# A change to a kernel

A Trainium2 kernel in raw Bass for eight cores. Each change is traced through the code before it is run; then its result is given, and at the end why.

## The inputs

From the reference program:

~~~python
D_MODEL = 1024
BATCH = 16
SEQ = 4096
DEPTH = 4
N_META = 16
HEAD_DIM = 64
N_Q_HEADS = D_MODEL // HEAD_DIM
N_KV_HEADS = N_Q_HEADS // 4
GQA_GROUP = N_Q_HEADS // N_KV_HEADS
QKV_WIDTH = (N_Q_HEADS + 2 * N_KV_HEADS) * HEAD_DIM
WINDOW = 128
BLOCK = WINDOW
ROPE_THETA = 10000.0
LRU_WIDTH = D_MODEL
LRU_BLOCKS = 4
LRU_BLOCK_W = LRU_WIDTH // LRU_BLOCKS
CONV_W = 4
LRU_C = 8.0
D_FF = 256 * (-(-(8 * D_MODEL) // (3 * 256)))
N_ATTN_LAYERS = (DEPTH + 1) // 2
N_LRU_LAYERS = DEPTH // 2
ALPHA = (2.0 * DEPTH) ** 0.25
BETA = (8.0 * DEPTH) ** -0.25
LN_EPS = 1e-5
kernel_name = 'hybrid_swa_sink_rglru_deepnorm_meta'
def setup_inputs(seed: int = 0) -> dict:
    key = jax.random.key(seed)
    ks = jax.random.split(key, 20)
    D = D_MODEL
    NA, NL = N_ATTN_LAYERS, N_LRU_LAYERS
    nrm = jax.random.normal
    x = nrm(ks[0], (BATCH, SEQ, D), jnp.float32)
    meta_tokens = nrm(ks[1], (N_META, D), jnp.float32)
    attn_w_qkv = nrm(ks[2], (NA, D, QKV_WIDTH), jnp.float32) * D ** -0.5
    attn_sinks = nrm(ks[3], (NA, N_Q_HEADS), jnp.float32)
    attn_w_o = nrm(ks[4], (NA, N_Q_HEADS * HEAD_DIM, D), jnp.float32) * (N_Q_HEADS * HEAD_DIM) ** -0.5 * BETA
    lru_w_in = nrm(ks[5], (NL, D, 2 * LRU_WIDTH), jnp.float32) * D ** -0.5
    lru_conv_w = nrm(ks[6], (NL, CONV_W, LRU_WIDTH), jnp.float32) * CONV_W ** -0.5
    lru_conv_b = 0.01 * nrm(ks[7], (NL, LRU_WIDTH), jnp.float32)
    lru_w_a = nrm(ks[8], (NL, LRU_BLOCKS, LRU_BLOCK_W, LRU_BLOCK_W), jnp.float32) * LRU_BLOCK_W ** -0.5
    lru_b_a = 0.01 * nrm(ks[9], (NL, LRU_BLOCKS, LRU_BLOCK_W), jnp.float32)
    lru_w_i = nrm(ks[10], (NL, LRU_BLOCKS, LRU_BLOCK_W, LRU_BLOCK_W), jnp.float32) * LRU_BLOCK_W ** -0.5
    lru_b_i = 0.01 * nrm(ks[11], (NL, LRU_BLOCKS, LRU_BLOCK_W), jnp.float32)
    a_c = jax.random.uniform(ks[12], (NL, LRU_WIDTH), jnp.float32, minval=0.9, maxval=0.999)
    a0 = a_c ** (1.0 / LRU_C)
    lru_lambda = jnp.log(a0) - jnp.log1p(-a0)
    lru_w_out = nrm(ks[13], (NL, LRU_WIDTH, D), jnp.float32) * LRU_WIDTH ** -0.5 * BETA
    ffn_w_gate_up = nrm(ks[14], (DEPTH, D, 2 * D_FF), jnp.float32) * D ** -0.5
    ffn_w_down = nrm(ks[15], (DEPTH, D_FF, D), jnp.float32) * D_FF ** -0.5 * BETA
    ln_mix_g = 1.0 + 0.05 * nrm(ks[16], (DEPTH, D), jnp.float32)
    ln_mix_b = 0.05 * nrm(ks[17], (DEPTH, D), jnp.float32)
    ln_ffn_g = 1.0 + 0.05 * nrm(ks[18], (DEPTH, D), jnp.float32)
    ln_ffn_b = 0.05 * nrm(ks[19], (DEPTH, D), jnp.float32)
    return {'x': x, 'meta_tokens': meta_tokens,
            'attn_w_qkv': attn_w_qkv, 'attn_sinks': attn_sinks, 'attn_w_o': attn_w_o,
            'lru_w_in': lru_w_in, 'lru_conv_w': lru_conv_w, 'lru_conv_b': lru_conv_b,
            'lru_w_a': lru_w_a, 'lru_b_a': lru_b_a, 'lru_w_i': lru_w_i, 'lru_b_i': lru_b_i,
            'lru_lambda': lru_lambda, 'lru_w_out': lru_w_out,
            'ffn_w_gate_up': ffn_w_gate_up, 'ffn_w_down': ffn_w_down,
            'ln_mix_g': ln_mix_g, 'ln_mix_b': ln_mix_b, 'ln_ffn_g': ln_ffn_g, 'ln_ffn_b': ln_ffn_b}
~~~

## The kernel

This version passes the check below. Parts that the changes do not touch are left out, as marked.

~~~python
import numpy as np
from contextlib import ExitStack
import concourse.bass as bass
import concourse.mybir as mybir
from concourse.bass_utils import run_bass_kernel_spmd
F32 = mybir.dt.float32
BF16 = mybir.dt.bfloat16
AF = mybir.ActivationFunctionType
ALU = mybir.AluOpType
TNAME = {AF.Tanh: "Tanh", AF.Exp: "Exp", AF.Ln: "Ln", AF.Sqrt: "Sqrt", AF.Gelu_apprx_tanh: "Gelu"}
D = 1024
KC = 8
DFF = 2816
FC = 22
HC = 11
NMETA = 16
DEPTH = 4
NLAY = 4
ALPHA = (2.0 * DEPTH) ** 0.25
EPS = 1e-5
OFF = 4
M0 = OFF
R0 = OFF + NMETA
CH = 512
NB = CH // 128
W = R0 + CH
SLOT = 2048
ORDER = [0, 4, 1, 5, 2, 6, 3, 7, 8, 12, 9, 13, 10, 14, 11, 15]
class Res:
    __slots__ = ("w", "r", "psum", "tw", "te", "tr")
    def __init__(self, psum=False):
        self.w = None
        self.r = {}
        self.psum = psum
        self.tw = 0.0
        self.te = ""
        self.tr = {}
class Eng:
    def __init__(self, name, eng, sem):
        self.name, self.eng, self.sem, self.cnt, self.seen = name, eng, sem, 0, {}
        self.t = 0.0
        self.busy = 0.0
class DSem:
    def __init__(self, key, sem):
        self.key, self.sem, self.cnt = key, sem, 0
def units(c0, c1):
# ... lines 47 to 54 left out
class Buf:
    def __init__(self, t, nk):
        self.t = t
        self.res = [[Res() for _ in range(NB + 1)] for _ in range(nk)]
    def rs(self, k, c0, c1):
        return [self.res[k][u] for u in units(c0, c1)]
    def rsk(self, ks, c0, c1):
        return [self.res[k][u] for k in ks for u in units(c0, c1)]
TABS = {"Tanh": (0, 11), "Exp": (0, 6), "Ln": (5, 6), "Sqrt": (3,), "Gelu": (11,)}
LAT = 0.07
MODEL = []
WIN = 72
class Atom:
    __slots__ = ("en", "items", "preds", "succ", "done", "idx", "filler", "mark", "bank")
    def __init__(self, en, idx, filler):
        self.en, self.idx, self.filler = en, idx, filler
        self.items, self.preds, self.succ = [], set(), []
        self.done, self.mark, self.bank = False, None, None
class Flow:
    def __init__(self, gen):
        self.gen, self.pending, self.lw, self.lr = gen, [], {}, {}
        self.open, self.idx, self.filler = None, 0, False
        self.block, self.ended = None, False
    def new(self, en):
        at = Atom(en, self.idx, self.filler)
        self.idx += 1
        self.pending.append(at)
        return at
    def add(self, at, item):
        at.items.append(item)
        reads, writes = item[1], item[2]
# ... lines 86 to 107 left out
class Sched:
    def __init__(self, nc, es):
        self.nc = nc
        self.es = es
        self.E = {}
        for n, a in [("pe", nc.tensor), ("act", nc.scalar), ("dve", nc.vector), ("pool", nc.gpsimd), ("sp", nc.sync)]:
            self.E[n] = Eng(n, a, es.enter_context(nc.semaphore("s_" + n)))
        self.nds = 0
        self.cur = None
        self.tab = -1
        self.dmat = 0.0
        self.turn = {}
    def dsem(self):
        self.nds += 1
        return DSem("d%d" % self.nds, self.es.enter_context(self.nc.semaphore("d%d" % self.nds)))
# ... lines 123 to 155 left out
    def op(self, en, fn, reads=(), writes=(), inc=True, dur=0.7, tab=None, bank=None, glue=False):
        item = (fn, reads, writes, inc, dur, tab, None)
        f = self.cur
        if f is None:
            at = Atom(en, 0, False)
            at.items.append(item)
            self.commit(at)
            return
        at = f.open
        if not (en == "pe" and at is not None and (glue or (at.bank == bank and len(at.items) < 4))):
            at = f.new(en)
            at.bank = bank
        f.open = at if en == "pe" else None
        f.add(at, item)
    def dma(self, qn, ds, parts, reads=(), writes=(), kb=256):
        item = (parts, reads, writes, True, kb, None, ds)
        f = self.cur
        if f is None:
            at = Atom(qn, 0, False)
            at.items.append(item)
            self.commit(at)
            return
        f.open = None
        f.add(f.new(qn), item)
# ... lines 180 to 209 left out
        for fn, reads, writes, inc, dur, tab, ds in at.items:
# ... lines 211 to 223 left out
        for i, (fn, reads, writes, inc, dur, tab, ds) in enumerate(at.items):
# ... lines 225 to 257 left out
        at.done = True
        for x in at.succ:
            x.preds.discard(at)
    def fill(self, f):
        while not f.ended and len(f.pending) < WIN:
            if f.block is not None:
                if self.turn.get(f.block[0], 0) < f.block[1]:
                    return
                f.block = None
            self.cur = f
            try:
                v = next(f.gen)
            except StopIteration:
                f.ended = True
                v = None
            if v is not None:
                if v[0] == "acquire":
                    f.block = (v[1], v[2])
                elif v[0] == "release":
                    self.marker(v[1])
                    f.filler = False
                else:
                    f.filler = v[1]
            f.open = None
            self.cur = None
    def run(self, flows):
        while True:
            best = None
            marked = False
            for f in flows:
                self.fill(f)
                f.pending = [a for a in f.pending if not a.done]
                for at in f.pending:
                    if at.preds:
                        continue
                    if at.mark is not None:
                        self.commit(at)
                        marked = True
                        break
                    t = self.estimate(at)
                    if best is None or t < best[0] - 1e-6:
                        best = (t, at)
            if marked:
                continue
            if best is None:
                assert all(f.ended and not f.pending for f in flows)
                return
            self.commit(best[1])
class Ring:
    def __init__(self, S, slots, scr, scr_r):
        self.S, self.slots, self.scr, self.scr_r = S, slots, scr, scr_r
        self.seq = []
        self.issued = 0
        self.used = 0
    def _issue(self):
        pid, cols, src, cast = self.seq[self.issued]
        t, r, ld, st, cd = self.slots[self.issued % len(self.slots)]
# ... lines 315 to 323 left out
        pid, cols, src, cast = self.seq[self.used]
        t, r, ld, st, cd = self.slots[self.used % n]
# ... lines 326 to 329 left out
def split(U, first):
    n = (U * 128 + NMETA + CH - 1) // CH
    sizes = [U // n] * n
    order = list(range(1, n, 2)) + list(range((n - 1) // 2 * 2, -1, -2)) if first else (
        list(range(0, n, 2)) + list(range(n // 2 * 2 - 1, 0, -2)))
    for i in order[:U % n]:
        sizes[i] += 1
    return [(sum(sizes[:i]), sizes[i]) for i in range(n)]
class Stream:
    def place(self, c, block):
        self.u0, self.nu = block
        self.meta = self.s == 0 and c == 0
        self.c0 = M0 if self.meta else R0
        self.c1 = R0 + 128 * self.nu
        self.p0 = 0 if self.meta else NMETA + 128 * self.u0
    def __init__(self, s, h, hb, banks):
        self.s, self.h, self.hb, self.banks, self.bi = s, h, hb, banks, 0
    def bank(self, lo=0, hi=4):
        self.bi += 1
        return self.banks[lo + self.bi % (hi - lo)]
def build(NSEQ, SEQ, layers):
    T = NMETA + SEQ
    nc = bass.Bass("TRN2", target_bir_lowering=False, dynamic_dma_scratch_size=4096)
    dt = lambda name, shape: nc.dram_tensor(name, shape, F32, kind="ExternalInput").ap()
    hin = dt("hin", [NSEQ, D, T])
    hout = nc.dram_tensor("hout", [NSEQ, D, T], F32, kind="ExternalOutput").ap()
# ... lines 356 to 367 left out
    def flat(ap, cols):
        return lambda t: [(t[:, 0:cols], ap)]
    npc = [0]
    def number(pieces):
        out = []
        for cols, src in pieces:
            out.append((npc[0], cols, src))
            npc[0] += 1
        return out
    ffn_pieces, mix_pieces = [], []
# ... lines 378 to 388 left out
        ffn_pieces.append(number([(2048, flat(wgu_d[l, jj], 2048)) for jj in range(FC)] +
                                 [(HC * 128, flat(wdn_d[l, m, hh], HC * 128)) for m in range(KC) for hh in range(2)]))
    scr = nc.dram_tensor("wscr", [npc[0], 128, SLOT], BF16, kind="Internal").ap()
    scr_r = [Res() for _ in range(npc[0])]
    with ExitStack() as es:
        S = Sched(nc, es)
        sb = lambda name, shape, d=F32: es.enter_context(nc.sbuf_tensor(name, shape, d))
        banks = [(es.enter_context(nc.psum_tensor("ps%d" % i, [128, 512], F32)), Res(True), i) for i in range(8)]
        streams = []
        for s in range(NSEQ):
            streams.append(Stream(s, Buf(sb("h%d" % s, [128, KC, W]), KC), Buf(sb("hb%d" % s, [128, KC, W], BF16), KC),
                                  banks[4 * s:4 * s + 4]))
        actf_b = Buf(sb("actf", [128, FC, W], BF16), FC)
        actm = Buf(sb("actm", [128, 16, W], BF16), 16)
        fring = Ring(S, [(sb("wf%d" % i, [128, SLOT], BF16), Res(), S.dsem(), S.dsem(), S.dsem()) for i in range(5)], scr, scr_r)
        mring = Ring(S, [(sb("wm%d" % i, [128, SLOT], BF16), Res(), S.dsem(), S.dsem(), S.dsem()) for i in range(3)], scr, scr_r)
        prm = sb("prm_s", [128, 272])
        prm_r = Res()
        cst = sb("cst_s", [128, 1536], BF16)
        cst_r = Res()
        ident = cst[:, 0:128]
        perm = cst[:, 128:256]
        onesD = cst[:, 256:384]
# ... lines 412 to 415 left out
        drv_r = Res()
        sgt = sb("sgt", [128, 2, 512])
        sgt_r = [Res() for _ in range(2)]
        lnz = sb("lnz", [128, 2 * NSEQ, 512])
        lnz_r = [Res() for _ in range(2 * NSEQ)]
        lnst = sb("lnst", [128, 2, 512])
        lnst_r = [Res(), Res()]
        lnsq = sb("lnsq", [128, 4, 512], BF16)
        lnsq_r = [Res() for _ in range(4)]
        xbr = sb("xbr", [128, 4, 512], BF16)
        xbr_r = [Res() for _ in range(4)]
# ... lines 427 to 432 left out
        hst = sb("hst", [128, NSEQ, 2, KC])
        hst_r = [[[Res() for _ in range(KC)] for _ in range(2)] for _ in range(NSEQ)]
        chist = sb("chist", [128, NSEQ, 2, KC, 4], BF16)
        chist_r = [[Res() for _ in range(2)] for _ in range(NSEQ)]
        dg = sb("dg", [128, 4, 1024], BF16)
        dg_r = [Res() for _ in range(32)]
        arena = sb("arena", [128, 12288])
        aprev = [[]]
        def ares(acur, c0, c1):
            r = Res()
            for a0, a1, o in aprev[0]:
                if a0 < c1 and a1 > c0:
                    for t in list(o.r.values()) + ([o.w] if o.w is not None else []):
                        x = r.r.get(t[0])
                        if x is None or x[2] < t[2]:
                            r.r[t[0]] = t
                    for k, v in list(o.tr.items()) + [(o.te, o.tw)]:
                        r.tr[k] = max(r.tr.get(k, 0.0), v)
            acur.append((c0, c1, r))
            return r
        ld_ds = [[S.dsem() for _ in range(KC)] for _ in range(NSEQ)]
        st_ds = [[S.dsem() for _ in range(KC)] for _ in range(NSEQ)]
        c_ds = S.dsem()
        c2_ds = S.dsem()
        rp_ds = S.dsem()
        lnc = [0] * NSEQ
        lnk = [0] * NSEQ
        def free(ap):
            n = 1
            for x in list(ap.shape)[1:]:
                n *= x
            return n
        def mm(bk, p0, p1, n, lhsT, rhs, start, stop, reads, inc=None, glue=False, dur=None):
            S.op("pe", lambda e: e.matmul(bk[0][p0:p1, 0:n], lhsT, rhs, start=start, stop=stop),
                 reads=reads, writes=[bk[1]], inc=(stop if inc is None else inc),
                 dur=max(n / 2400.0, 0.105) if dur is None else dur, bank=bk[2], glue=glue)
        def actf(out, in_, func, reads, writes, bias=None, scale=None):
            kw = {}
            d = 0.2 + free(out) * 0.00076
            if bias is not None:
                kw["bias"] = bias
                d += 0.0 if isinstance(bias, float) else 0.1
            if scale is not None:
                kw["scale"] = scale
                d += 0.0 if isinstance(scale, float) else 0.1
            tab = TNAME.get(func)
            S.op("act", lambda e: e.activation(out, in_, func, **kw), reads=reads, writes=writes, dur=d, tab=tab)
        def tt(out, a, b, op, reads, writes, eng="dve", rate=0.00122):
            S.op(eng, lambda e: e.tensor_tensor(out, a, b, op), reads=reads, writes=writes,
                 dur=0.07 + free(out) * (rate if eng == "dve" else 0.00245))
        def stt(out, a, sc, b, op0, op1, reads, writes):
            S.op("dve", lambda e: e.scalar_tensor_tensor(out, a, sc, b, op0, op1), reads=reads, writes=writes,
                 dur=0.07 + free(out) * 0.00122)
        def tsc(out, a, s1, s2, op0, op1, reads, writes, eng="dve"):
            if op1 is None:
                S.op(eng, lambda e: e.tensor_scalar(out, a, s1, None, op0), reads=reads, writes=writes,
                     dur=0.12 + free(out) * 0.00122)
            else:
                S.op(eng, lambda e: e.tensor_scalar(out, a, s1, s2, op0, op1), reads=reads, writes=writes,
                     dur=0.12 + free(out) * 0.00127)
        def cpy(out, a, reads, writes):
            S.op("dve", lambda e: e.tensor_copy(out, a), reads=reads, writes=writes, dur=0.07 + free(out) * 0.00122)
        def pcol(i):
            return prm[:, i:i + 1]
        S.dma("sp", c_ds, [(prm[:], prm_d)], writes=[prm_r])
# ... lines 498 to 518 left out
        class Stats:
            def __init__(self, st):
                self.st = st
                self.bm, self.be = st.banks[0], st.banks[1]
                self.q = []
                self.i = 0
            def produced(self, m):
                h = self.st.h
                c0, c1 = self.st.c0, self.st.c1
                n = c1 - c0
                sl = 2 * self.st.s + lnc[self.st.s] % 2
                lnc[self.st.s] += 1
                hr = h.rs(m, c0, c1)
                actf(xbr[:, sl, 0:n], h.t[:, m, c0:c1], AF.Copy, hr, [xbr_r[sl]])
                actf(lnsq[:, sl, 0:n], h.t[:, m, c0:c1], AF.Square, hr, [lnsq_r[sl]])
                self.q.append(sl)
            def flush(self, keep):
                while len(self.q) > keep:
                    sl = self.q.pop(0)
                    i = self.i
                    self.i = i + 1
                    n = self.st.c1 - self.st.c0
                    mm(self.bm, 0, 128, n, onesD, xbr[:, sl, 0:n], i == 0, i == KC - 1, [xbr_r[sl], cst_r], inc=True)
                    mm(self.be, 0, 128, n, onesD, lnsq[:, sl, 0:n], i == 0, i == KC - 1, [lnsq_r[sl], cst_r], inc=True)
        def ln_s2(q, bm, be, n, eps):
            actf(lnst[:, q, 0:n], bm[0][:, 0:n], AF.Square, [bm[1]], [lnst_r[q]])
            tt(lnst[:, q, 0:n], be[0][:, 0:n], lnst[:, q, 0:n], ALU.subtract, [be[1], lnst_r[q]], [lnst_r[q]])
            actf(lnst[:, q, 0:n], lnst[:, q, 0:n], AF.Ln, [lnst_r[q]], [lnst_r[q]], bias=eps)
            actf(be[0][:, 0:n], lnst[:, q, 0:n], AF.Exp, [lnst_r[q]], [be[1]], scale=-0.5)
        def ln_s3(st, c0, c1, bm, br, gi, bi, k, want_hb):
            h, hb = st.h, st.hb
            n = c1 - c0
# ... lines 551 to 559 left out
            tsc(h.t[:, k, c0:c1], lnz[:, q, 0:n], pcol(gi + k), pcol(bi + k), ALU.mult, ALU.add,
                [lnz_r[q], prm_r], hr, eng="pool")
        def ln_tail(st, gi, bi, eps, want_hb=True):
            bm, be = st.banks[0], st.banks[1]
            ln_s2(st.s, bm, be, st.c1 - st.c0, eps)
            yield None
            for k in range(KC):
                ln_s3(st, st.c0, st.c1, bm, be, gi, bi, k, want_hb)
                yield None
        def ffn(st, l):
            h, hb = st.h, st.hb
            subs = [(st.c0, st.c1)]
            for j in range(FC):
                t, r = fring.next()
                wg = t[:, 0:1024].rearrange("p (k n) -> p k n", k=KC)
                wu = t[:, 1024:2048].rearrange("p (k n) -> p k n", k=KC)
                for (c0, c1) in subs:
                    n = c1 - c0
                    bg, bu = st.bank(), st.bank()
                    for k in range(KC):
                        mm(bg, 0, 128, n, wg[:, k, :], hb.t[:, k, c0:c1], k == 0, k == KC - 1, [r] + hb.rs(k, c0, c1))
                    q = j % 2
                    actf(sgt[:, q, 0:n], bg[0][:, 0:n], AF.Tanh, [bg[1]], [sgt_r[q]], scale=0.5)
                    stt(sgt[:, q, 0:n], sgt[:, q, 0:n], 1.0, bg[0][:, 0:n], ALU.add, ALU.mult,
                        [sgt_r[q], bg[1]], [sgt_r[q]])
                    yield None
                    for k in range(KC):
                        mm(bu, 0, 128, n, wu[:, k, :], hb.t[:, k, c0:c1], k == 0, k == KC - 1, [r] + hb.rs(k, c0, c1))
                    tt(actf_b.t[:, j, c0:c1], sgt[:, q, 0:n], bu[0][:, 0:n], ALU.mult, [sgt_r[q], bu[1]],
                       actf_b.rs(j, c0, c1))
                    yield None
            acc = Stats(st)
            for m in range(KC):
                bks = {}
                for hh in range(2):
                    t, r = fring.next()
                    wd = t[:, 0:HC * 128].rearrange("p (j n) -> p j n", j=HC)
                    for (c0, c1) in subs:
                        n = c1 - c0
                        if hh == 0:
                            bks[c0] = st.bank(2, 4)
                        bk = bks[c0]
                        for jj in range(HC):
                            j = hh * HC + jj
                            mm(bk, 0, 128, n, wd[:, jj, :], actf_b.t[:, j, c0:c1], j == 0, j == FC - 1,
                               [r] + actf_b.rs(j, c0, c1), inc=(jj == HC - 1))
                        if hh == 1:
                            if m == KC - 1 and (c0, c1) == subs[-1]:
                                yield ("release", "F")
                            hr = h.rs(m, c0, c1)
                            stt(h.t[:, m, c0:c1], h.t[:, m, c0:c1], 2.0 * ALPHA, bk[0][:, 0:n], ALU.mult, ALU.add,
                                hr + [bk[1]], hr)
                            acc.produced(m)
                    if hh == 0:
                        acc.flush(0)
                    yield None
            acc.flush(0)
            yield None
        def out_proj(st, gi, bi, eps, scale):
            h, hb = st.h, st.hb
            subs = [(st.c0, st.c1)]
            acc = Stats(st)
            for m in range(KC):
                if m % 2 == 0:
                    t, r = mring.next()
                    wv = t[:, 0:2048].rearrange("p (k n) -> p k n", k=KC)
                for (c0, c1) in subs:
                    n = c1 - c0
                    mh = m % 2
                    bk = st.bank(2, 4)
                    for k in range(KC):
                        mm(bk, 0, 128, n, wv[:, k, mh * 128:(mh + 1) * 128], hb.t[:, k, c0:c1],
                           k == 0, k == KC - 1, [r] + hb.rs(k, c0, c1))
                    if m == KC - 1 and (c0, c1) == subs[-1]:
                        yield ("release", "M")
                    hr = h.rs(m, c0, c1)
                    stt(h.t[:, m, c0:c1], h.t[:, m, c0:c1], scale * ALPHA, bk[0][:, 0:n], ALU.mult, ALU.add,
                        hr + [bk[1]], hr)
                    acc.produced(m)
                yield None
                acc.flush(1)
            acc.flush(0)
            yield None
            yield from ln_tail(st, gi, bi, eps)
        def attention(st, l, c):
# ... lines 645 to 648 left out
            CW, CE = 128 * nu, st.c1
# ... lines 650 to 654 left out
            V = a16[:, 1024:2048].rearrange("p (b n) -> p b n", b=NB)
# ... lines 656 to 722 left out
                for s2 in range(1, NSEQ):
                    cpy(kcar[:, s2, j, :, 0:16], kcar[:, 0, j, :, 0:16], [kcar_r[0][j][0]], [kcar_r[s2][j][0]])
                    cpy(vcar[0:16, s2, j, 0, :], vcar[0:16, 0, j, 0, :], [vcar_r[0][j][0]], [vcar_r[s2][j][0]])
            def keygroups(u, pair):
                gs = []
                for half in range(2):
                    g = 2 * pair + half
                    lo, hi = 64 * half, 64 * half + 64
                    vs = slice(g * 64, (g + 1) * 64)
                    kg = [(kcar[lo:hi, s, j, pair, 0:128], kcar_r[s][j], vcar[:, s, j, 0, vs],
                           [vcar_r[s][j][0]], 16, 1 if u == 0 else None)]
                    b = u - 1
                    if b == 0 and c > 0:
                        kg.append((kcar[lo:hi, s, j, pair, 16:144], [kcar_r[s][j][1]],
                                   vcar[:, s, j, 1, vs], [vcar_r[s][j][1]], 128, 0))
                    elif b > 0:
                        kg.append((kT[lo:hi, pair, (b - 1) * 128:b * 128], [kT_r[pair][b - 1]],
                                   V[:, b - 1, vs], [V_r[b - 1]], 128, 0))
                    if u > 0:
                        kg.append((kT[lo:hi, pair, b * 128:(b + 1) * 128], [kT_r[pair][b]],
                                   V[:, b, vs], [V_r[b]], 128, 1))
                    gs.append(kg)
                return list(zip(*gs))
# ... lines 746 to 748 left out
            def geom(u):
                return (M0, 16) if u == 0 else (R0 + 128 * (u - 1), 128)
            def scores(u, pair, kgs):
                ua, nq = geom(u)
                N = 4 * nq
# ... lines 754 to 778 left out
            def pv(u, pair, ex, first, last):
                ua, nq = geom(u)
                N = 4 * nq
                for half in range(2):
                    E_, Er, vap, vres, nk = ex[half]
                    mm(bo, 64 * half, 64 * half + 64, N, vap, E_[:, 0:N], first, last, vres + [Er], inc=False,
                       glue=half == 1, dur=0.03 if half else 0.03 + N / 2400.0)
                for half in range(2):
                    E_, Er, vap, vres, nk = ex[half]
                    mm(bd, 64 * half, 64 * half + 64, N, ones16 if nk == 16 else ones64, E_[:, 0:N], first, last,
                       [cst_r, Er], inc=(half == 1), glue=True, dur=0.03 if half else 0.03 + N / 2400.0)
            ncnt = [0]
            def norm(u, pair):
                ua, nq = geom(u)
                N = 4 * nq
                q = ncnt[0] % 2
                ncnt[0] += 1
                sk = drv[:, 32 + j * 8 + pair * 4:32 + j * 8 + pair * 4 + 4]
                skb = bass.AP(sk.tensor, sk.offset, [list(sk.ap[0]), [1, 4], [0, nq]])
                d3 = dn[:, q, 0:N].rearrange("p (a b) -> p a b", a=4)
                tt(d3, skb, bd[0][:, 0:N].rearrange("p (a b) -> p a b", a=4), ALU.add, [bd[1], drv_r], [dn_r[q]])
                actf(dn[:, q, 0:N], dn[:, q, 0:N], AF.Ln, [dn_r[q]], [dn_r[q]])
                actf(dn[:, q, 0:N], dn[:, q, 0:N], AF.Exp, [dn_r[q]], [dn_r[q]], scale=-1.0)
                ores = hb.rsk(range(4 * pair, 4 * pair + 4), ua, ua + nq)
                tt(hb.t[:, 4 * pair:4 * pair + 4, ua:ua + nq],
                   d3, bo[0][:, 0:N].rearrange("p (a b) -> p a b", a=4), ALU.mult,
                   [bo[1], dn_r[q]], ores)
# ... lines 806 to 816 left out
                        yield None
            pv(*prev)
            norm(prev[0], prev[1])
            if c < len(st.blocks) - 1:
                actf(kcar[:, s, j, :, 16:144], kT[:, :, CW - 128:CW], AF.Copy,
                     [kT_r[0][nu - 1], kT_r[1][nu - 1]], [kcar_r[s][j][1]])
                actf(vcar[:, s, j, 1, :], V[:, nu - 1, :], AF.Copy, [V_r[nu - 1]], [vcar_r[s][j][1]])
# ... lines 824 to 826 left out
        def lru(st, l, c):
# ... lines 828 to 831 left out
            CW, CE = 128 * nu, st.c1
            subs = [(st.c0, st.c1)]
            acur = []
            pb = 128 + j * 64
            y = arena[:, 0:4096].rearrange("p (k n) -> p k n", k=KC)
            y_r = [ares(acur, 512 * i, 512 * i + 512) for i in range(KC)]
            yb = arena[:, 4096:5120].bitcast(BF16).rearrange("p (k n) -> p k n", k=4)
            yb_r = [ares(acur, 4096 + 256 * i, 4352 + 256 * i) for i in range(4)]
            tm = arena[:, 5120:12288].rearrange("p (s n) -> p s n", s=14)
            tm_r = [ares(acur, 5120 + 512 * i, 5632 + 512 * i) for i in range(14)]
            fc = st.c0
            cpy(actm.t[:, 8:16, fc - 3:fc], chist[:, s, j, :, 0:3], [chist_r[s][j]], actm.rsk(range(8, 16), fc - 3, fc))
            for oc in range(16):
# ... lines 845 to 848 left out
                for (c0, c1) in subs:
# ... lines 850 to 854 left out
                    ar = actm.rs(oc, c0, c1)
                    if oc < 8:
                        actf(actm.t[:, oc, c0:c1], bk[0][:, 0:n], AF.Gelu_apprx_tanh, [bk[1]], ar)
                        if True:
                            for i4 in range(4):
                                tap, k4 = i4, oc
                                tsc(dg[:, tap, k4 * 128:(k4 + 1) * 128], ident, pcol(pb + tap * 8 + k4), None,
                                    ALU.mult, None, [cst_r, prm_r], [dg_r[8 * tap + k4]])
                    else:
                        cpy(actm.t[:, oc, c0:c1], bk[0][:, 0:n], [bk[1]], ar)
                    yield None
# ... lines 866 to 873 left out
            tcnt = [0]
            def conv(k, c0, c1):
                n = c1 - c0
                bk = st.bank()
                for tap in range(4):
                    mm(bk, 0, 128, n, dg[:, tap, k * 128:(k + 1) * 128], actm.t[:, 8 + k, c0 - 3 + tap:c1 - 3 + tap],
                       tap == 0, tap == 3, [dg_r[8 * tap + k]] + actm.rs(8 + k, c0 - 3, c1))
                actf(y[:, k, 0:n], bk[0][:, 0:n], AF.Identity, [bk[1], prm_r], [y_r[k]], bias=pcol(pb + 32 + k))
                tsc(yb[:, k % 4, 0:n], bk[0][:, 0:n], pcol(pb + 32 + k), None, ALU.add, None, [bk[1], prm_r], [yb_r[k % 4]])
            def gates(k, c0, c1):
                n = c1 - c0
                kq = k % 4
                blk, mh = k // 2, k % 2
                br_, bi_ = st.bank(), st.bank()
                for g, bk in enumerate((br_, bi_)):
                    for kk in range(2):
                        yk = (2 * blk + kk) % 4
                        mm(bk, 0, 128, n, wg[g][:, blk, kk, mh * 128:(mh + 1) * 128], yb[:, yk, 0:n],
                           kk == 0, kk == 1, [ra if g == 0 else ri, yb_r[yk]])
                TH, TI = 8 + (tcnt[0] % 2), 10 + (tcnt[0] % 2)
                tcnt[0] += 1
                actf(tm[:, TH, 0:n], br_[0][:, 0:n], AF.Tanh, [br_[1], drv_r], [tm_r[TH]],
                     bias=drv[:, 64 + j * 8 + k:64 + j * 8 + k + 1], scale=0.5)
                actf(tm[:, TI, 0:n], bi_[0][:, 0:n], AF.Tanh, [bi_[1], drv_r], [tm_r[TI]],
                     bias=drv[:, 80 + j * 8 + k:80 + j * 8 + k + 1], scale=0.5)
                actf(tm[:, kq, 0:n], tm[:, TH, 0:n], AF.Exp, [tm_r[TH], drv_r], [tm_r[kq]],
                     bias=drv[:, j * 8 + k:j * 8 + k + 1], scale=drv[:, j * 8 + k:j * 8 + k + 1])
                tt(tm[:, 4 + kq, 0:n], tm[:, kq, 0:n], tm[:, kq, 0:n], ALU.mult, [tm_r[kq]], [tm_r[4 + kq]], eng="pool")
                stt(y[:, k, 0:n], tm[:, TI, 0:n], 1.0, y[:, k, 0:n], ALU.add, ALU.mult, [tm_r[TI], y_r[k]], [y_r[k]])
            def scan(k, c0, c1):
                n = c1 - c0
                kq = k % 4
                HS = 12 + (k % 2)
                tt(y[:, k, 0:n], y[:, k, 0:n], tm[:, 4 + kq, 0:n], ALU.mult, [y_r[k], tm_r[4 + kq]], [y_r[k]], eng="pool")
                S.op("dve", lambda e: e.tensor_tensor_scan(tm[:, HS, 0:n], tm[:, kq, 0:n], y[:, k, 0:n],
                                                           hst[:, s, j, k:k + 1], ALU.mult, ALU.add),
                     reads=[tm_r[kq], y_r[k], hst_r[s][j][k]], writes=[tm_r[HS]], dur=0.1 + n * 0.0033)
                cpy(hst[:, s, j, k:k + 1], tm[:, HS, n - 1:n], [tm_r[HS]], [hst_r[s][j][k]])
                if small:
                    for s2 in range(1, NSEQ):
                        cpy(hst[:, s2, j, k:k + 1], tm[:, HS, NMETA - 1:NMETA], [tm_r[HS]], [hst_r[s2][j][k]])
                tt(hb.t[:, k, c0:c1], tm[:, HS, 0:n], actm.t[:, k, c0:c1], ALU.mult,
                   [tm_r[HS]] + actm.rs(k, c0, c1), hb.rs(k, c0, c1))
            for (c0, c1) in sorted(subs):
                n = c1 - c0
                for kb in range(2):
# ... lines 920 to 934 left out
        def load_h(st, c):
            s, c0, c1 = st.s, st.c0, st.c1
            h, hb = st.h, st.hb
            for k in range(KC):
                S.dma("sp", ld_ds[s][k], [(h.t[:, k, c0:c1], hin[s, k * 128:(k + 1) * 128, st.p0:st.p0 + c1 - c0])],
                      writes=h.rs(k, c0, c1))
            yield None
            for k in range(KC):
                actf(hb.t[:, k, c0:c1], h.t[:, k, c0:c1], AF.Copy, h.rs(k, c0, c1), hb.rs(k, c0, c1))
                yield None
        def store_h(st, c):
            s = st.s
            p0 = NMETA + 128 * st.u0
            for k in range(KC):
                S.dma("sp", st_ds[s][k], [(hout[s, k * 128:(k + 1) * 128, p0:p0 + 128 * st.nu], st.h.t[:, k, R0:st.c1])],
                      reads=st.h.rs(k, R0, st.c1))
        def tail(st, c, l):
            yield from ln_tail(st, l * 32 + 16, l * 32 + 24, 4.0 * EPS, l < NLAY - 1)
            if l == NLAY - 1:
                yield None
                store_h(st, c)
                yield None
        for st in streams:
            st.blocks = split(SEQ // 128, st.s == 0)
        jobs = [(c, l) for c in range(len(streams[0].blocks)) for l in range(NLAY)]
        cast = lambda s, c: s == 0 and c == 0
        for i, (c, l) in enumerate(jobs):
            for s in range(NSEQ):
                mring.seq += [p + (cast(s, c),) for p in mix_pieces[l]]
                fring.seq += [p + (cast(s, c),) for p in ffn_pieces[l]]
        def sequence(st):
            for i, (c, l) in enumerate(jobs):
                if l == 0:
                    st.place(c, st.blocks[c])
                    yield from load_h(st, c)
                yield ("acquire", "M", NSEQ * i + st.s)
                if l % 2 == 0:
                    yield from attention(st, l, c)
                else:
                    yield from lru(st, l, c)
                yield ("acquire", "F", NSEQ * i + st.s)
                yield ("filler", True)
                yield from ffn(st, l)
                yield ("filler", False)
                yield from tail(st, c, l)
        S.run([Flow(sequence(st)) for st in streams])
        MODEL.append(({n: (e.t, e.busy) for n, e in S.E.items()}, S.dmat))
        for s in range(NSEQ):
            for k in range(KC):
                S.E["sp"].eng.wait_ge(st_ds[s][k].sem, st_ds[s][k].cnt)
    return nc
def _consts():
# ... lines 987 to 998 left out
    cst[:, 512:1024] = np.tile(mprev, (1, 4))
    cst[:, 1024:1536] = np.tile(mcur, (1, 4))
# ... lines 1001 to 1014 left out
def _vec(v):
    return np.ascontiguousarray(np.asarray(v, np.float32).reshape(8, 128).T)
# ... lines 1017 to 1025 left out
        for tap in range(4):
# ... lines 1027 to 1038 left out
    def tiles(w):
        n = w.shape[-1] // 256
        return np.ascontiguousarray(w.reshape(w.shape[0], KC, 128, n, 256).transpose(0, 3, 2, 1, 4).reshape(w.shape[0], n, 128, 2048))
    def gates(w):
        return np.ascontiguousarray(w.reshape(2, 4, 2, 128, 256).transpose(0, 3, 1, 2, 4).reshape(2, 128, 2048))
# ... lines 1044 to 1068 left out
LAYER_GROUPS = [[0, 1, 2, 3]]
def kernel(**inp):
    x = np.asarray(inp["x"], np.float32)
    B, SEQ, _ = x.shape
    ncores = 8
    NSEQ = B // ncores
    T = NMETA + SEQ
# ... lines 1076 to 1086 left out
        hT, _ = run_layers(hT, shared, grp, NSEQ, SEQ, ncores)
# ... lines 1088 to 1093 left out
~~~

## The check

Each version is built for the chip and then run in the instruction-level simulator with its race detector on. The run must end, and the outputs must be finite and agree with the reference within bounds. A version can fail by a data race, a semaphore race, a deadlock, NaN or inf, wrong values, a read of memory that it has not written, or a refusal by the build. The simulator fills memory that was never written with NaN and refuses most reads of bytes that still belong to an earlier tile.

## Change 1, to the kernel above

~~~diff
--- before.py
+++ after.py
@@ -25,6 +25,7 @@
 NB = CH // 128
 W = R0 + CH
 SLOT = 2048
+NY = 5
 ORDER = [0, 4, 1, 5, 2, 6, 3, 7, 8, 12, 9, 13, 10, 14, 11, 15]
 class Res:
     __slots__ = ("w", "r", "psum", "tw", "te", "tr")
@@ -281,9 +282,11 @@
             f.open = None
             self.cur = None
     def run(self, flows):
+        flows = list(flows)
         while True:
             best = None
             marked = False
+            flows = [f for f in flows if not f.ended or any(not a.done for a in f.pending)]
             for f in flows:
                 self.fill(f)
                 f.pending = [a for a in f.pending if not a.done]
@@ -330,22 +333,22 @@
 def split(U, first):
     n = (U * 128 + NMETA + CH - 1) // CH
     sizes = [U // n] * n
-    order = list(range(1, n, 2)) + list(range((n - 1) // 2 * 2, -1, -2)) if first else (
-        list(range(0, n, 2)) + list(range(n // 2 * 2 - 1, 0, -2)))
-    for i in order[:U % n]:
+    for i in range(1, 1 + U % n):
         sizes[i] += 1
     return [(sum(sizes[:i]), sizes[i]) for i in range(n)]
 class Stream:
-    def place(self, c, block):
+    def __init__(self, s, c, block, buf, banks):
+        self.s, self.banks, self.bi = s, banks, 0
+        self.h, self.hb = buf
+        self.lo = 0
         self.u0, self.nu = block
         self.meta = self.s == 0 and c == 0
         self.c0 = M0 if self.meta else R0
         self.c1 = R0 + 128 * self.nu
         self.p0 = 0 if self.meta else NMETA + 128 * self.u0
-    def __init__(self, s, h, hb, banks):
-        self.s, self.h, self.hb, self.banks, self.bi = s, h, hb, banks, 0
     def bank(self, lo=0, hi=4):
         self.bi += 1
+        lo = max(lo, self.lo)
         return self.banks[lo + self.bi % (hi - lo)]
 def build(NSEQ, SEQ, layers):
     T = NMETA + SEQ
@@ -394,10 +397,7 @@
         S = Sched(nc, es)
         sb = lambda name, shape, d=F32: es.enter_context(nc.sbuf_tensor(name, shape, d))
         banks = [(es.enter_context(nc.psum_tensor("ps%d" % i, [128, 512], F32)), Res(True), i) for i in range(8)]
-        streams = []
-        for s in range(NSEQ):
-            streams.append(Stream(s, Buf(sb("h%d" % s, [128, KC, W]), KC), Buf(sb("hb%d" % s, [128, KC, W], BF16), KC),
-                                  banks[4 * s:4 * s + 4]))
+        bufs = [(Buf(sb("h%d" % i, [128, KC, W]), KC), Buf(sb("hb%d" % i, [128, KC, W], BF16), KC)) for i in range(NSEQ + 1)]
         actf_b = Buf(sb("actf", [128, FC, W], BF16), FC)
         actm = Buf(sb("actm", [128, 16, W], BF16), 16)
         fring = Ring(S, [(sb("wf%d" % i, [128, SLOT], BF16), Res(), S.dsem(), S.dsem(), S.dsem()) for i in range(5)], scr, scr_r)
@@ -434,9 +434,7 @@
         hst_r = [[[Res() for _ in range(KC)] for _ in range(2)] for _ in range(NSEQ)]
         chist = sb("chist", [128, NSEQ, 2, KC, 4], BF16)
         chist_r = [[Res() for _ in range(2)] for _ in range(NSEQ)]
-        dg = sb("dg", [128, 4, 1024], BF16)
-        dg_r = [Res() for _ in range(32)]
-        arena = sb("arena", [128, 12288])
+        arena = sb("arena", [128, max(6784, 512 * NY + 6144)])
         aprev = [[]]
         def ares(acur, c0, c1):
             r = Res()
@@ -526,11 +524,22 @@
                 h = self.st.h
                 c0, c1 = self.st.c0, self.st.c1
                 n = c1 - c0
-                sl = 2 * self.st.s + lnc[self.st.s] % 2
+                hr = h.rs(m, c0, c1)
+                z = 2 * self.st.s
+                if m < KC - 2:
+                    actf(lnz[:, z + m % 2, 0:n], h.t[:, m, c0:c1], AF.Square, hr, [lnz_r[z + m % 2]])
+                    if m % 2 == 0:
+                        return
+                sl = z + lnc[self.st.s] % 2
                 lnc[self.st.s] += 1
-                hr = h.rs(m, c0, c1)
-                actf(xbr[:, sl, 0:n], h.t[:, m, c0:c1], AF.Copy, hr, [xbr_r[sl]])
-                actf(lnsq[:, sl, 0:n], h.t[:, m, c0:c1], AF.Square, hr, [lnsq_r[sl]])
+                if m < KC - 2:
+                    tt(xbr[:, sl, 0:n], h.t[:, m - 1, c0:c1], h.t[:, m, c0:c1], ALU.add, h.rs(m - 1, c0, c1) + hr,
+                       [xbr_r[sl]], eng="pool")
+                    tt(lnsq[:, sl, 0:n], lnz[:, z, 0:n], lnz[:, z + 1, 0:n], ALU.add, [lnz_r[z], lnz_r[z + 1]],
+                       [lnsq_r[sl]], eng="pool")
+                else:
+                    actf(xbr[:, sl, 0:n], h.t[:, m, c0:c1], AF.Copy, hr, [xbr_r[sl]])
+                    actf(lnsq[:, sl, 0:n], h.t[:, m, c0:c1], AF.Square, hr, [lnsq_r[sl]])
                 self.q.append(sl)
             def flush(self, keep):
                 while len(self.q) > keep:
@@ -538,8 +547,8 @@
                     i = self.i
                     self.i = i + 1
                     n = self.st.c1 - self.st.c0
-                    mm(self.bm, 0, 128, n, onesD, xbr[:, sl, 0:n], i == 0, i == KC - 1, [xbr_r[sl], cst_r], inc=True)
-                    mm(self.be, 0, 128, n, onesD, lnsq[:, sl, 0:n], i == 0, i == KC - 1, [lnsq_r[sl], cst_r], inc=True)
+                    mm(self.bm, 0, 128, n, onesD, xbr[:, sl, 0:n], i == 0, i == KC // 2, [xbr_r[sl], cst_r], inc=True)
+                    mm(self.be, 0, 128, n, onesD, lnsq[:, sl, 0:n], i == 0, i == KC // 2, [lnsq_r[sl], cst_r], inc=True)
         def ln_s2(q, bm, be, n, eps):
             actf(lnst[:, q, 0:n], bm[0][:, 0:n], AF.Square, [bm[1]], [lnst_r[q]])
             tt(lnst[:, q, 0:n], be[0][:, 0:n], lnst[:, q, 0:n], ALU.subtract, [be[1], lnst_r[q]], [lnst_r[q]])
@@ -614,6 +623,8 @@
                         acc.flush(0)
                     yield None
             acc.flush(0)
+            if l == NLAY - 1:
+                yield ("release", "D%d" % st.s)
             yield None
         def out_proj(st, gi, bi, eps, scale):
             h, hb = st.h, st.hb
@@ -723,6 +734,9 @@
                 for s2 in range(1, NSEQ):
                     cpy(kcar[:, s2, j, :, 0:16], kcar[:, 0, j, :, 0:16], [kcar_r[0][j][0]], [kcar_r[s2][j][0]])
                     cpy(vcar[0:16, s2, j, 0, :], vcar[0:16, 0, j, 0, :], [vcar_r[0][j][0]], [vcar_r[s2][j][0]])
+            if c > 0 and l == 0:
+                yield ("acquire", "T%d" % s, c)
+                st.lo = 0
             def keygroups(u, pair):
                 gs = []
                 for half in range(2):
@@ -817,7 +831,7 @@
                         yield None
             pv(*prev)
             norm(prev[0], prev[1])
-            if c < len(st.blocks) - 1:
+            if c < nblk - 1:
                 actf(kcar[:, s, j, :, 16:144], kT[:, :, CW - 128:CW], AF.Copy,
                      [kT_r[0][nu - 1], kT_r[1][nu - 1]], [kcar_r[s][j][1]])
                 actf(vcar[:, s, j, 1, :], V[:, nu - 1, :], AF.Copy, [V_r[nu - 1]], [vcar_r[s][j][1]])
@@ -833,12 +847,14 @@
             subs = [(st.c0, st.c1)]
             acur = []
             pb = 128 + j * 64
-            y = arena[:, 0:4096].rearrange("p (k n) -> p k n", k=KC)
-            y_r = [ares(acur, 512 * i, 512 * i + 512) for i in range(KC)]
-            yb = arena[:, 4096:5120].bitcast(BF16).rearrange("p (k n) -> p k n", k=4)
-            yb_r = [ares(acur, 4096 + 256 * i, 4352 + 256 * i) for i in range(4)]
-            tm = arena[:, 5120:12288].rearrange("p (s n) -> p s n", s=14)
-            tm_r = [ares(acur, 5120 + 512 * i, 5632 + 512 * i) for i in range(14)]
+            y = arena[:, 0:512 * NY].rearrange("p (k n) -> p k n", k=NY)
+            y_r = [ares(acur, 512 * i, 512 * i + 512) for i in range(NY)]
+            b0 = 512 * NY
+            yb = arena[:, b0:b0 + 1024].bitcast(BF16).rearrange("p (k n) -> p k n", k=4)
+            yb_r = [ares(acur, b0 + 256 * i, b0 + 256 * i + 256) for i in range(4)]
+            b1 = b0 + 1024
+            tm = arena[:, b1:b1 + 5120].rearrange("p (s n) -> p s n", s=10)
+            tm_r = [ares(acur, b1 + 512 * i, b1 + 512 * i + 512) for i in range(10)]
             fc = st.c0
             cpy(actm.t[:, 8:16, fc - 3:fc], chist[:, s, j, :, 0:3], [chist_r[s][j]], actm.rsk(range(8, 16), fc - 3, fc))
             for oc in range(16):
@@ -855,11 +871,6 @@
                     ar = actm.rs(oc, c0, c1)
                     if oc < 8:
                         actf(actm.t[:, oc, c0:c1], bk[0][:, 0:n], AF.Gelu_apprx_tanh, [bk[1]], ar)
-                        if True:
-                            for i4 in range(4):
-                                tap, k4 = i4, oc
-                                tsc(dg[:, tap, k4 * 128:(k4 + 1) * 128], ident, pcol(pb + tap * 8 + k4), None,
-                                    ALU.mult, None, [cst_r, prm_r], [dg_r[8 * tap + k4]])
                     else:
                         cpy(actm.t[:, oc, c0:c1], bk[0][:, 0:n], [bk[1]], ar)
                     yield None
@@ -874,12 +885,13 @@
             tcnt = [0]
             def conv(k, c0, c1):
                 n = c1 - c0
-                bk = st.bank()
-                for tap in range(4):
-                    mm(bk, 0, 128, n, dg[:, tap, k * 128:(k + 1) * 128], actm.t[:, 8 + k, c0 - 3 + tap:c1 - 3 + tap],
-                       tap == 0, tap == 3, [dg_r[8 * tap + k]] + actm.rs(8 + k, c0 - 3, c1))
-                actf(y[:, k, 0:n], bk[0][:, 0:n], AF.Identity, [bk[1], prm_r], [y_r[k]], bias=pcol(pb + 32 + k))
-                tsc(yb[:, k % 4, 0:n], bk[0][:, 0:n], pcol(pb + 32 + k), None, ALU.add, None, [bk[1], prm_r], [yb_r[k % 4]])
+                xr = actm.rs(8 + k, c0 - 3, c1)
+                tsc(y[:, k % NY, 0:n], actm.t[:, 8 + k, c0 - 3:c1 - 3], pcol(pb + k), pcol(pb + 32 + k), ALU.mult, ALU.add,
+                    xr + [prm_r], [y_r[k % NY]])
+                for tap in range(1, 4):
+                    stt(y[:, k % NY, 0:n], actm.t[:, 8 + k, c0 - 3 + tap:c1 - 3 + tap], pcol(pb + tap * 8 + k), y[:, k % NY, 0:n],
+                        ALU.mult, ALU.add, xr + [prm_r, y_r[k % NY]], [y_r[k % NY]])
+                actf(yb[:, k % 4, 0:n], y[:, k % NY, 0:n], AF.Copy, [y_r[k % NY]], [yb_r[k % 4]])
             def gates(k, c0, c1):
                 n = c1 - c0
                 kq = k % 4
@@ -890,30 +902,30 @@
                         yk = (2 * blk + kk) % 4
                         mm(bk, 0, 128, n, wg[g][:, blk, kk, mh * 128:(mh + 1) * 128], yb[:, yk, 0:n],
                            kk == 0, kk == 1, [ra if g == 0 else ri, yb_r[yk]])
-                TH, TI = 8 + (tcnt[0] % 2), 10 + (tcnt[0] % 2)
+                TI = 8 + (tcnt[0] % 2)
                 tcnt[0] += 1
-                actf(tm[:, TH, 0:n], br_[0][:, 0:n], AF.Tanh, [br_[1], drv_r], [tm_r[TH]],
+                actf(tm[:, kq, 0:n], br_[0][:, 0:n], AF.Tanh, [br_[1], drv_r], [tm_r[kq]],
                      bias=drv[:, 64 + j * 8 + k:64 + j * 8 + k + 1], scale=0.5)
                 actf(tm[:, TI, 0:n], bi_[0][:, 0:n], AF.Tanh, [bi_[1], drv_r], [tm_r[TI]],
                      bias=drv[:, 80 + j * 8 + k:80 + j * 8 + k + 1], scale=0.5)
-                actf(tm[:, kq, 0:n], tm[:, TH, 0:n], AF.Exp, [tm_r[TH], drv_r], [tm_r[kq]],
+                actf(tm[:, kq, 0:n], tm[:, kq, 0:n], AF.Exp, [tm_r[kq], drv_r], [tm_r[kq]],
                      bias=drv[:, j * 8 + k:j * 8 + k + 1], scale=drv[:, j * 8 + k:j * 8 + k + 1])
                 tt(tm[:, 4 + kq, 0:n], tm[:, kq, 0:n], tm[:, kq, 0:n], ALU.mult, [tm_r[kq]], [tm_r[4 + kq]], eng="pool")
-                stt(y[:, k, 0:n], tm[:, TI, 0:n], 1.0, y[:, k, 0:n], ALU.add, ALU.mult, [tm_r[TI], y_r[k]], [y_r[k]])
+                stt(y[:, k % NY, 0:n], tm[:, TI, 0:n], 1.0, y[:, k % NY, 0:n], ALU.add, ALU.mult, [tm_r[TI], y_r[k % NY]], [y_r[k % NY]])
             def scan(k, c0, c1):
                 n = c1 - c0
                 kq = k % 4
-                HS = 12 + (k % 2)
-                tt(y[:, k, 0:n], y[:, k, 0:n], tm[:, 4 + kq, 0:n], ALU.mult, [y_r[k], tm_r[4 + kq]], [y_r[k]], eng="pool")
-                S.op("dve", lambda e: e.tensor_tensor_scan(tm[:, HS, 0:n], tm[:, kq, 0:n], y[:, k, 0:n],
+                hs, hs_r = y[:, k % NY, :], y_r[k % NY]
+                tt(y[:, k % NY, 0:n], y[:, k % NY, 0:n], tm[:, 4 + kq, 0:n], ALU.mult, [y_r[k % NY], tm_r[4 + kq]], [y_r[k % NY]], eng="pool")
+                S.op("dve", lambda e: e.tensor_tensor_scan(hs[:, 0:n], tm[:, kq, 0:n], y[:, k % NY, 0:n],
                                                            hst[:, s, j, k:k + 1], ALU.mult, ALU.add),
-                     reads=[tm_r[kq], y_r[k], hst_r[s][j][k]], writes=[tm_r[HS]], dur=0.1 + n * 0.0033)
-                cpy(hst[:, s, j, k:k + 1], tm[:, HS, n - 1:n], [tm_r[HS]], [hst_r[s][j][k]])
+                     reads=[tm_r[kq], y_r[k % NY], hst_r[s][j][k]], writes=[hs_r], dur=0.1 + n * 0.0033)
+                cpy(hst[:, s, j, k:k + 1], hs[:, n - 1:n], [hs_r], [hst_r[s][j][k]])
                 if small:
                     for s2 in range(1, NSEQ):
-                        cpy(hst[:, s2, j, k:k + 1], tm[:, HS, NMETA - 1:NMETA], [tm_r[HS]], [hst_r[s2][j][k]])
-                tt(hb.t[:, k, c0:c1], tm[:, HS, 0:n], actm.t[:, k, c0:c1], ALU.mult,
-                   [tm_r[HS]] + actm.rs(k, c0, c1), hb.rs(k, c0, c1))
+                        cpy(hst[:, s2, j, k:k + 1], hs[:, NMETA - 1:NMETA], [hs_r], [hst_r[s2][j][k]])
+                tt(hb.t[:, k, c0:c1], hs[:, 0:n], actm.t[:, k, c0:c1], ALU.mult,
+                   [hs_r] + actm.rs(k, c0, c1), hb.rs(k, c0, c1))
             for (c0, c1) in sorted(subs):
                 n = c1 - c0
                 for kb in range(2):
@@ -951,33 +963,44 @@
         def tail(st, c, l):
             yield from ln_tail(st, l * 32 + 16, l * 32 + 24, 4.0 * EPS, l < NLAY - 1)
             if l == NLAY - 1:
-                yield None
+                yield ("release", "T%d" % st.s)
                 store_h(st, c)
                 yield None
-        for st in streams:
-            st.blocks = split(SEQ // 128, st.s == 0)
-        jobs = [(c, l) for c in range(len(streams[0].blocks)) for l in range(NLAY)]
+        plan = [split(SEQ // 128, q == 0) for q in range(NSEQ)]
+        nblk = len(plan[0])
         cast = lambda s, c: s == 0 and c == 0
-        for i, (c, l) in enumerate(jobs):
-            for s in range(NSEQ):
-                mring.seq += [p + (cast(s, c),) for p in mix_pieces[l]]
-                fring.seq += [p + (cast(s, c),) for p in ffn_pieces[l]]
-        def sequence(st):
-            for i, (c, l) in enumerate(jobs):
-                if l == 0:
-                    st.place(c, st.blocks[c])
-                    yield from load_h(st, c)
-                yield ("acquire", "M", NSEQ * i + st.s)
+        for c in range(nblk):
+            for l in range(NLAY):
+                for s in range(NSEQ):
+                    mring.seq += [p + (cast(s, c),) for p in mix_pieces[l]]
+                    fring.seq += [p + (cast(s, c),) for p in ffn_pieces[l]]
+        def block(st, c, n):
+            if n > NSEQ:
+                yield ("acquire", "H", n - NSEQ)
+            yield from load_h(st, c)
+            if c > 0:
+                yield ("acquire", "D%d" % st.s, c)
+                st.lo = 2
+            for l in range(NLAY):
+                turn = NSEQ * (c * NLAY + l) + st.s
+                yield ("acquire", "M", turn)
                 if l % 2 == 0:
                     yield from attention(st, l, c)
                 else:
                     yield from lru(st, l, c)
-                yield ("acquire", "F", NSEQ * i + st.s)
+                yield ("acquire", "F", turn)
                 yield ("filler", True)
                 yield from ffn(st, l)
                 yield ("filler", False)
                 yield from tail(st, c, l)
-        S.run([Flow(sequence(st)) for st in streams])
+            yield ("release", "H")
+        flows = []
+        for c in range(nblk):
+            for s in range(NSEQ):
+                n = NSEQ * c + s
+                st = Stream(s, c, plan[s][c], bufs[n % (NSEQ + 1)], banks[4 * s:4 * s + 4])
+                flows.append(Flow(block(st, c, n)))
+        S.run(flows)
         MODEL.append(({n: (e.t, e.busy) for n, e in S.E.items()}, S.dmat))
         for s in range(NSEQ):
             for k in range(KC):
~~~

### Trace

1. The hunks in diff order.
 - `NY = 5` is a new constant.
 - `run` copies `flows` and prunes finished ones.
 - `split` gives the extra units to blocks 1 to U%n.
 - `Stream` is now built per block. It takes a `buf` pair and a `lo` that raises the floor of `bank()`.
 - `bufs` holds NSEQ+1 = 3 pairs of h and hb in place of 2.
 - `dg` and `dg_r` go, and `arena` shrinks from 12288 to max(6784, 8704) = 8704 columns.
 - `Stats.produced` pairs chunks 0 to 5 through `lnz` and Pool adds. `flush` stops at i == 4.
 - New tokens: `D%d` released after the last FFN, `T%d` after the last tail, `H` at block end.
 - `st.blocks` becomes `nblk`.
 - `lru` has new arena offsets, 10 `tm` slots and `y` indexed by k % NY. The convolution moves to DVE, and the scan writes in place.
 - The driver makes one flow per (c, s), with buffer n % 3 and banks 4s to 4s+3. `ld_ds[s][k]` and `st_ds[s][k]` stay indexed by s.

2. `split` with SEQ = 4096: U = 32, n = 4623 // 512 = 9, sizes start at 3, and U % n = 5, so blocks 1 to 5 become 4. Block 0 keeps 3 units, and with the meta tokens it is 16 + 384 = 400 columns. The largest block is 512 columns, one bank. The sum is 3 + 20 + 9 = 32.

3. Statistics count. m = 0, 2 and 4 return early. m = 1, 3 and 5 append a pair, and m = 6 and 7 append singly. That is 5 entries, i = 0..4, with start at 0 and stop at `i == KC // 2` = 4. In `out_proj`, `flush(1)` leaves one entry, so at most two `xbr` slots are live before the next flush. In `ffn`, `flush(0)` runs at hh == 0 of the next m. The Pool adds read `h`, `lnz` and write `xbr`, `lnsq`, all in SBUF, so the rule that GpSimd cannot touch PSUM is kept.

4. Can another flow clobber `lnz[z]` between the square at m = 4 and the add at m = 5? The indices are 2s and 2s+1. A second flow of the same s reaches its own `Stats` only after `("acquire", "T%d" % s, c)`, which follows the previous block's `ln_tail`. The slot choice in `ln_s3` is left out. The shape `2 * NSEQ` and the per-stream `lnk` are consistent with a per-stream choice, but do not prove it.

5. Banks during overlap. After D, block c still uses `st.banks[0]` and `[1]` in `ln_tail`. Block c+1 sets `st.lo = 2`, so `bank()` gives 2 + bi % 2, that is bank 2 or 3. T resets `lo` to 0 only after that tail. Direct uses of `st.banks` in attention are left out. The printed floor separates the two flows.

6. Is there a cycle among the tokens? Block (c+1, 0) holds M at turn 8(c+1) while it waits for T. The tail of (c, 0) that releases T asks for neither M nor F. D for (c, s) needs F turn 8c+6+s, which depends only on earlier turns. H for block n waits for n-2 releases, and blocks 0 to n-3 do not depend on n. There is no cycle. Pruned flows are ended with every atom done, so the final assert holds.

7. Could H be satisfied out of order, letting block n overwrite buffer (n-3) % 3? Block n-2 would have to finish before block n-3. Each later block's last FFN starts only after its predecessor's F release, so it would have to outrun one short tail. This is possible only under an odd greedy order, and it is unlikely.

8. LRU layout: `y` 0:2560, `yb` 2560:3584, `tm` 3584:8704, which ends exactly at the arena's size. `tm` indices are 0–3, 4–7 and 8–9, all inside 10. Tap 0 uses `pcol(pb + k)` and taps 1 to 3 use `pb + tap*8 + k`, the same columns as the removed diagonals; the bias is `pb + 32 + k`. Reads start at c0-3 = 1 in the meta block, which the history copy covers.

9. Is `y` clobbered with five slots? conv(5) reuses slot 0, so scan(0) must come before it. The body of the `kb` loop is left out. `tm[kq]` and `yb[k % 4]` already bound a batch to four chunks, and a batch of four fits in five slots. The in-place scan reads and writes the same element positions, and `hst`, its initial value, is a separate tensor.

10. SBUF bytes: three h/hb pairs are 76608. `actf` 23408, `actm` 17024, rings 32768, `prm` 1088, `cst` 3072, `sgt` 4096, `lnz` 8192, `lnst`, `lnsq` and `xbr` 12288, `hst` and `chist` 384, arena 34816. The sum is 213744. Indices printed for `drv`, `kcar` and `vcar` suggest at least 384 + 2304 + 4096 = 6784 more, so 220528 or above. The limit is about 229376 less the 4096 scratch, so about 225,000. The change itself adds 25536 - 8192 - 14336 = 3008 bytes. It is tight, yet by this count it fits; the exact hidden shapes are not printed.

11. Load semaphores. `S.dma("sp", ld_ds[s][k], [(h.t[:, k, c0:c1], ...)], writes=h.rs(...))`. Before the change, block c+1 loaded into the same `h`. It had to follow the readers of block c, and those had waited for the first load. What orders the two loads now? Block n = 0 is (0, 0) with buffer 0. Block n = 2 is (1, 0) with buffer 2, whose Res objects are fresh. The gate is `if n > NSEQ`, and 2 > 2 is false, so flow 2 calls `load_h` at once; `("acquire", "D0", 1)` stands after the load. Both use `ld_ds[0][k]`.

12. With real values for k = 0: the block 0 load raises `ld_ds[0][0]` from 0 to 16, and the block 2 load raises it to 32. The hb copy of block 0 needs ≥ 16. On the printed dependencies nothing makes SP wait for the first load, because the second writes different bytes. `run` picks the lowest estimate, and the loads have no predecessors, so block 2's loads are likely to be issued soon after those of blocks 0 and 1. The Trainium skill's DMA page says two DMAs in flight on one semaphore let the first's wait pass on a mixture of partial increments. One SP queue does not order their completion.

13. Can a hidden line close this? `commit` and `add` are left out. A wait for the semaphore's earlier count before each new DMA would close it, but no printed line shows one. Later blocks (n ≥ 3) reuse a buffer, so their load waits for block n-3's users of it, and their previous same-stream load was likely consumed long before. The exposed case is the first prefetch.

14. Stores: successive same-stream blocks also share `st_ds[s][k]` from different buffers. At the end, blocks 15 and 17 share it, and the closing wait asks for the full count, which needs every increment. No partial wait is exposed there.

15. Weighing. Steps 2 to 6 and 8 close on printed lines; 7, 9 and 10 leave small doubts. The shared `ld_ds[0][k]` between blocks 0 and 2 is a place where the removed buffer reuse took an ordering with it. It would be met at the first hb copies, ahead of any value comparison. The forecast is a semaphore race, unless the unseen commit code serialises DMAs per semaphore.

Verdict before the run: it fails with a semaphore race (chance of passing: 50 in 100).

### Result

The version failed with a semaphore race.

~~~text
SemaphoreRace: SP (I-105) increments semaphore 129:d25 from 16 to 32 and is not ordered after Activation (I-116)'s wait for it >= 16, which can be met by SP (I-87) (incremented it to 16) and also by this update: on hardware the wait may pass after either.
~~~

## Trying a fix

Step 11 found this fault. d25 is likely `ld_ds[0][0]`, as 24 ring semaphores precede it; I-87 is block 0's load, I-105 block 2's, and I-116 the hb copy waiting for 16. The repair keys load semaphores by buffer, and `st_ds` likewise, since step 14's stores alternate buffers too.

~~~diff
--- before.py
+++ after.py
@@ -449,6 +449,6 @@
             acur.append((c0, c1, r))
             return r
-        ld_ds = [[S.dsem() for _ in range(KC)] for _ in range(NSEQ)]
-        st_ds = [[S.dsem() for _ in range(KC)] for _ in range(NSEQ)]
+        ld_ds = [[S.dsem() for _ in range(KC)] for _ in range(NSEQ + 1)]
+        st_ds = [[S.dsem() for _ in range(KC)] for _ in range(NSEQ + 1)]
         c_ds = S.dsem()
         c2_ds = S.dsem()
@@ -949,5 +949,5 @@
             h, hb = st.h, st.hb
             for k in range(KC):
-                S.dma("sp", ld_ds[s][k], [(h.t[:, k, c0:c1], hin[s, k * 128:(k + 1) * 128, st.p0:st.p0 + c1 - c0])],
+                S.dma("sp", ld_ds[st.b][k], [(h.t[:, k, c0:c1], hin[s, k * 128:(k + 1) * 128, st.p0:st.p0 + c1 - c0])],
                       writes=h.rs(k, c0, c1))
             yield None
@@ -959,5 +959,5 @@
             p0 = NMETA + 128 * st.u0
             for k in range(KC):
-                S.dma("sp", st_ds[s][k], [(hout[s, k * 128:(k + 1) * 128, p0:p0 + 128 * st.nu], st.h.t[:, k, R0:st.c1])],
+                S.dma("sp", st_ds[st.b][k], [(hout[s, k * 128:(k + 1) * 128, p0:p0 + 128 * st.nu], st.h.t[:, k, R0:st.c1])],
                       reads=st.h.rs(k, R0, st.c1))
         def tail(st, c, l):
@@ -1000,8 +1000,9 @@
                 n = NSEQ * c + s
                 st = Stream(s, c, plan[s][c], bufs[n % (NSEQ + 1)], banks[4 * s:4 * s + 4])
+                st.b = n % (NSEQ + 1)
                 flows.append(Flow(block(st, c, n)))
         S.run(flows)
         MODEL.append(({n: (e.t, e.busy) for n, e in S.E.items()}, S.dmat))
-        for s in range(NSEQ):
+        for s in range(NSEQ + 1):
             for k in range(KC):
                 S.E["sp"].eng.wait_ge(st_ds[s][k].sem, st_ds[s][k].cnt)
~~~

Block 2's loads now raise other semaphores than block 0's. The next load on one semaphore is block n+3's, which writes the same buffer and must follow its readers and its store. Sixteen semaphores are added; d25 has number 129, so the 256 on the core, of which some are reserved, should suffice. The closing wait covers all three buffers. The left-out bank uses, the `kb` loop and the order of H releases may still hide a fault, so a pass is likely, not certain. Chance of passing: 77 in 100.

The patched version passed the check.

The pass confirms that load semaphores kept per buffer remove the race; the patched version was not run on a chip. The patch cures the fault, adds no wait between block 0's and block 2's loads, and gives up only sixteen more semaphores. That `d25` is `ld_ds[0][0]` rests on left-out lines making no earlier `dsem` call. The `st_ds` hunks were not tested alone, so the run does not prove them needed.

## Why change 1 failed

The message names a wait that either of two unordered increments can meet; the Trainium skill's DMA page advises one semaphore per in-flight slot, not one per stream. In the first kernel each stream reloaded its own `h`, and `writes=h.rs(...)` held the next load until the readers, which had passed the wait, were done. On a chip the later load's early parts can fill the count before the earlier data has landed; the page reports stale reads from this (not run).

The trace in hindsight. The forecast before the first run was right. Steps 11 and 12 decided it and hold. Step 13 rested on the left-out `commit` and `add`; the message settles that they add no wait between the two loads. Step 9 rested on the left-out `kb` loop, step 4 on the slot choice in `ln_s3`, step 5 on attention's left-out uses of `st.banks`, and step 10 on guessed hidden shapes. Step 15 was therefore wrong to say that steps 2 to 6 close on printed lines: steps 4 and 5 do not. The patched version keeps those parts unchanged, so space, the slots, the banks and the H order of step 7 hold in the simulator's run; they have not been tried on a chip. Step 14 looked only at the closing wait: in this kernel the load of block n + 3 also waits for block n's store before it overwrites the same `h`. The patched version splits `st_ds` too, so neither run settles whether the shared store semaphores were safe.

To carry over. When a change adds a buffer so that a load can run ahead, ask what made the second DMA on each semaphore wait before the buffers were split. If nothing still orders its increments after the wait for the first DMA, or after the increments which that wait counts, index the semaphores by buffer and not by stream, or restore that order.
